# Prologue reordering: separate early load and transpose of the norm gain, with the other vector transposes, the x 1/rms chain and the lower-bound softmax moved into the first branch

A Trainium2 kernel in raw Bass, reviewed for correctness before it was run.

## The reference

~~~python
import jax, jax.numpy as jnp
from jax import lax
import numpy as np
D_MODEL = 4096
BATCH = 1
SEQ = 256
DEPTH = 1
HGRN_HEADS = 16
HGRN_KEY_DIM = 128
HGRN_VAL_DIM = 128
HGRN_KEY_WIDTH = HGRN_HEADS * HGRN_KEY_DIM
HGRN_VAL_WIDTH = HGRN_HEADS * HGRN_VAL_DIM
CHUNK = 64
CONV_WIDTH = 2048
CONV_GROUPS = 16
CONV_K = 3
SPLIT_SIZES = (
    HGRN_KEY_WIDTH,
    HGRN_KEY_WIDTH,
    HGRN_VAL_WIDTH,
    HGRN_VAL_WIDTH,
    CONV_WIDTH,
    CONV_WIDTH,
    CONV_WIDTH,
    CONV_WIDTH,
    D_MODEL,
    D_MODEL,
)
IN_COLS = sum(SPLIT_SIZES)
EPS = 1e-6
kernel_name = "hgrn2_shortconv_gated_hybrid"
def rmsnorm(x, w):
    xf = x.astype(jnp.float32)
    y = xf * lax.rsqrt(jnp.mean(xf * xf, axis=-1, keepdims=True) + EPS)
    return (y * w.astype(jnp.float32)).astype(x.dtype)
def hgrn2_chunkwise(q, log_f, k, v):
    bsz, t_len, n_heads, dk = q.shape
    dv = v.shape[-1]
    n_chunks = t_len // CHUNK
    def to_chunks(a):
        return a.reshape(bsz, n_chunks, CHUNK, n_heads, a.shape[-1]).transpose(1, 0, 3, 2, 4)
    causal = jnp.tril(jnp.ones((CHUNK, CHUNK), dtype=bool))[:, :, None]
    def step(state, inp):
        qc, gc, kc, vc = inp
        b = jnp.cumsum(gc, axis=2)
        o_inter = jnp.einsum('bhtd,bhde->bhte', qc * jnp.exp(b), state)
        diff = b[:, :, :, None, :] - b[:, :, None, :, :]
        decay = jnp.exp(jnp.where(causal, diff, -jnp.inf))
        scores = jnp.einsum('bhtd,bhsd,bhtsd->bhts', qc, kc, decay)
        o_intra = jnp.einsum('bhts,bhse->bhte', scores, vc)
        b_last = b[:, :, -1:, :]
        state = (jnp.exp(b_last[:, :, 0, :])[..., None] * state
                 + jnp.einsum('bhsd,bhse->bhde', kc * jnp.exp(b_last - b), vc))
        return state, o_inter + o_intra
    s0 = jnp.zeros((bsz, n_heads, dk, dv), jnp.float32)
    _, o = lax.scan(step, s0, (to_chunks(q), to_chunks(log_f), to_chunks(k), to_chunks(v)))
    return o.transpose(1, 0, 3, 2, 4).reshape(bsz, t_len, n_heads, dv)
def causal_depthwise_conv(u, w):
    rhs = w.reshape(CONV_K, 1, u.shape[-1]).astype(u.dtype)
    return lax.conv_general_dilated(
        u, rhs, window_strides=(1,), padding=[(CONV_K - 1, 0)],
        dimension_numbers=('NWC', 'WIO', 'NWC'), feature_group_count=u.shape[-1])
def setup_inputs(seed: int = 0) -> dict:
    key = jax.random.key(seed)
    ks = jax.random.split(key, 12)
    f32 = jnp.float32
    x = jax.random.normal(ks[0], (BATCH, SEQ, D_MODEL), f32)
    norm_w = 1.0 + 0.02 * jax.random.normal(ks[1], (DEPTH, D_MODEL), f32)
    w_in = jax.random.normal(ks[2], (DEPTH, D_MODEL, IN_COLS), f32) * D_MODEL ** -0.5
    lb_logits = 0.5 * jax.random.normal(ks[3], (DEPTH + 1, HGRN_KEY_WIDTH), f32)
    hgrn_norm_w = 1.0 + 0.02 * jax.random.normal(ks[4], (DEPTH, HGRN_VAL_DIM), f32)
    conv_w = jax.random.normal(ks[5], (DEPTH, CONV_K, CONV_WIDTH), f32) * CONV_K ** -0.5
    w_branch_a = jax.random.normal(ks[6], (DEPTH, HGRN_VAL_WIDTH, D_MODEL), f32) * HGRN_VAL_WIDTH ** -0.5
    w_branch_b = jax.random.normal(ks[7], (DEPTH, CONV_WIDTH, D_MODEL), f32) * CONV_WIDTH ** -0.5
    gate_bias = 0.01 * jax.random.normal(ks[8], (DEPTH, 2, D_MODEL), f32)
    w_out = jax.random.normal(ks[9], (DEPTH, D_MODEL, D_MODEL), f32) * D_MODEL ** -0.5
    final_norm_w = 1.0 + 0.02 * jax.random.normal(ks[10], (D_MODEL,), f32)
    return {"x": x, "norm_w": norm_w, "w_in": w_in, "lb_logits": lb_logits,
            "hgrn_norm_w": hgrn_norm_w, "conv_w": conv_w, "w_branch_a": w_branch_a,
            "w_branch_b": w_branch_b, "gate_bias": gate_bias, "w_out": w_out,
            "final_norm_w": final_norm_w}
def reference(x, norm_w, w_in, lb_logits, hgrn_norm_w, conv_w, w_branch_a,
              w_branch_b, gate_bias, w_out, final_norm_w):
    bsz, t_len, _ = x.shape
    f32 = jnp.float32
    lower_bounds = jnp.cumsum(jax.nn.softmax(lb_logits.astype(f32), axis=0), axis=0)
    split_points = list(np.cumsum(SPLIT_SIZES)[:-1])
    h = x
    for layer in range(DEPTH):
        u = rmsnorm(h, norm_w[layer])
        proj = jnp.einsum('btd,dc->btc', u, w_in[layer])
        (a_q, a_f, a_i, a_g, c_b, c_c, c_h, c_g, g_a, g_b) = jnp.split(proj, split_points, axis=-1)
        lb = lower_bounds[layer]
        f = lb + (1.0 - lb) * jax.nn.sigmoid(a_f.astype(f32))
        log_f = jnp.log(f)
        k = 1.0 - f
        hs = (bsz, t_len, HGRN_HEADS)
        o_a = hgrn2_chunkwise(a_q.astype(f32).reshape(hs + (HGRN_KEY_DIM,)),
                              log_f.reshape(hs + (HGRN_KEY_DIM,)),
                              k.reshape(hs + (HGRN_KEY_DIM,)),
                              a_i.astype(f32).reshape(hs + (HGRN_VAL_DIM,)))
        o_a = rmsnorm(o_a, hgrn_norm_w[layer]).reshape(bsz, t_len, HGRN_VAL_WIDTH).astype(x.dtype)
        y_a = o_a * jax.nn.silu(a_g)
        conv = causal_depthwise_conv(c_c * c_h, conv_w[layer])
        y_b = (c_b * conv) * jax.nn.silu(c_g)
        z_a = jnp.einsum('btc,cd->btd', y_a, w_branch_a[layer])
        z_b = jnp.einsum('btc,cd->btd', y_b, w_branch_b[layer])
        merged = (jax.nn.sigmoid(g_a + gate_bias[layer, 0]) * z_a
                  + jax.nn.sigmoid(g_b + gate_bias[layer, 1]) * z_b)
        h = h + jnp.einsum('btd,de->bte', merged, w_out[layer])
    return rmsnorm(h, final_norm_w)
_drawn_inputs = setup_inputs
def setup_inputs(seed=0):
    import zlib
    import numpy as np
    out = dict(_drawn_inputs(seed))
    spreads = {}
    factors = {'norm_w': 3.142, 'hgrn_norm_w': 64.0, 'gate_bias': 25.331, 'final_norm_w': 8.137}
    for name, (base, spread) in spreads.items():
        noise = np.random.default_rng([zlib.crc32(name.encode()), seed]).standard_normal(out[name].shape)
        drawn = base * np.exp(spread * noise) if base else spread * noise
        out[name] = __import__('jax').numpy.asarray(drawn.astype(out[name].dtype))
    for name, factor in factors.items():
        out[name] = (out[name] * factor).astype(out[name].dtype)
    return out
~~~

## The kernel before

This version passed the check below.

Parts that the change does not touch are left out, as marked.

~~~python
import concourse.bass as bass
from concourse import mybir
from contextlib import ExitStack
F32 = mybir.dt.float32
F32R = mybir.dt.float32r
U32 = mybir.dt.uint32
ALU = mybir.AluOpType
ACT = mybir.ActivationFunctionType
AX = mybir.AxisListType
P = 128
T = 256
D = 4096
KT = D // P
BW = 2048
KB = BW // P
GW = 256
KC = 4
RING = 4
CD, CB = KT // KC, KB // KC
NP = BW // GW
NG = D // GW
XW = KC * P
XC = 1024
EARLY = 2
SLOTS = 16
LEVELS = (1, 2, 4, 8, 16, 32, 64, 128)
EPS = 1e-6
A_Q, A_F, A_I, A_G, C_B, C_C, C_H, C_G = (BW * n for n in range(8))
G_A, G_B = 8 * BW, 8 * BW + D
HGRN_GROUPS = (A_F, A_Q, A_I, A_G)
CONV_GROUPS = (C_G, C_C, C_H, C_B)
X_AHEAD = ((4, 5), (6,), (7,), ())
TURNS_BRANCH = 4 * CD // RING
TURNS_MERGE = (2 * CD + 2 * CB) // RING
TURNS_OUT = 2 * CD // RING
CONV_TURN = NP * TURNS_BRANCH
MERGE_TURN = 2 * CONV_TURN
OUT_TURN = MERGE_TURN + NG * TURNS_MERGE
CONV_GROUP = 4 * NP
MERGE_GROUP = 2 * CONV_GROUP
OUT_GROUP = MERGE_GROUP + 4 * NG
def build(nc, x, norm_w, w_in, lb_logits, hgrn_norm_w, conv_w, w_branch_a, w_branch_b,
          gate_bias, w_out, final_norm_w, out):
    ctx = ExitStack()
    with ctx:
        def sb(name, shape, dt=F32):
            return ctx.enter_context(nc.sbuf_tensor(name, shape, dt))
        def at(name, shape, offset, dt=F32):
            return nc.alloc_sbuf_tensor_at(name, shape, dt, offset=offset)
        def sem(name):
            return ctx.enter_context(nc.semaphore(name))
        base = (nc.sbuf_base + 31) // 32 * 32
        region_u = base
        region_y = region_u + KT * 2 * T * 4
        region_m = region_y + 2 * KB * 2 * T * 4
        region_end = region_m + KT * T * 4
        ctx.enter_context(nc.sbuf_tensor("arena", [P, (region_end - nc.sbuf_base + 3) // 4], F32))
        U = at("U", [P, KT, 2 * T], region_u, F32R)
        Y = at("Y", [P, 2 * KB, 2 * T], region_y, F32R)
        XS = at("XS", [P, 2, D], region_y)
        H = at("H", [P, 2, D], region_y)
        XR = at("XR", [P, 2, D], region_y + 2 * D * 4)
        MRG = at("MRG", [P, KT, T], region_m)
        FW = at("FW", [P, D], region_m)
        SQA = at("SQA", [P, XW], region_m)
        SQD = at("SQD", [P, XW], region_m + 4 * XW)
        VEC1 = at("VEC1", [P, P], region_m + 8 * XW)
        VEC2 = at("VEC2", [P, P], region_m + 8 * XW + 4 * P)
        ONES = at("ONES", [P, P], region_m + 8 * XW + 8 * P)
        W2 = 2 * T
        names = ["F", "V", "G", "SF", "SG", "PRE", "K", "SUF"]
        F, V, G, SF, SG, PRE, K, SUF = [at(n, [P, W2], region_m + 4 * W2 * i)
                                        for i, n in enumerate(names)]
        QX = at("QX", [P, 4, 192], region_m + 4 * W2 * len(names))
        QC = at("QC", [P, W2], region_m + 4 * W2 * len(names))
        scr = region_m + 4 * W2 * len(names) + 16 * 192
        KL = at("KL", [P, 2, W2], scr)
        UP = at("UP", [P, 2, T + 2], scr)
        QR = at("QR", [P, 2, T], scr + 16 * T)
        AD = at("AD", [P, 4, P], scr + 24 * T)
        AO = at("AO", [P, 2, P], scr + 32 * T)
        O = at("O", [P, W2], scr + 36 * T)
        O2 = at("O2", [P, W2], scr + 44 * T)
        RAW = [sb(f"RAW{i}", [P, KC, GW]) for i in range(RING)]
        WS = [sb(f"WS{i}", [P, KC, 2 * GW], F32R) for i in range(RING)]
        SM = [sb(f"SM{i}", [P, 2, T]) for i in range(2)]
        GA, GB, Z = [sb(n, [P, W2]) for n in ("GA", "GB", "Z")]
        MASK = sb("MASK", [P, 6 * 64])
        IDN = sb("IDN", [P, P])
        RB = sb("RB", [P, T])
        VT1 = sb("VT1", [P, P])
        VT2 = sb("VT2", [P, 49])
        LB = sb("LB", [P, 16])
        OMLB = sb("OMLB", [P, 16])
        LT = sb("LT", [P, 48])
        SSQ = sb("SSQ", [P, 2, NG])
        ST = sb("ST", [P, 20])
        RS = sb("RS", [P, 5, 4])
        EPT = sb("EPT", [P, 1])
        NW, HW0 = VT1[:, 0:KT], VT2[:, 48:49]
        PS = [ctx.enter_context(nc.psum_tensor(f"PS{i}", [P, 2, 512], F32)) for i in range(2)]
        SC = [ctx.enter_context(nc.psum_tensor(f"SC{i}", [P, 512], F32)) for i in range(2)]
        OB = ctx.enter_context(nc.psum_tensor("OB", [P, 512], F32))
        SS = ctx.enter_context(nc.psum_tensor("SS", [P, 512], F32))
        XB = [b[:, 0:T] for b in (PS[1][:, 0, :], PS[1][:, 1, :], SC[0], SC[1], OB, SS)]
        EPS_WRITTEN, IDN_WRITTEN, N_CONSTS = 1, 3, 19
        raw_loaded = [sem(f"raw_loaded{i}") for i in range(RING)]
        hi_ready = sem("hi_ready")
        lo_ready = sem("lo_ready")
        w_used = sem("w_used")
        small_out = sem("small_out")
        drained = sem("drained")
        x_loaded = [sem(f"x_loaded{i}") for i in range(CD)]
        vec_loaded = sem("vec_loaded")
        consts = sem("consts")
        x_sq = sem("x_sq")
        x_var = sem("x_var")
        x_std = sem("x_std")
        x_rstd = sem("x_rstd")
        x_spread = sem("x_spread")
        vec_turned = sem("vec_turned")
        vec_out = sem("vec_out")
        lb_shift = sem("lb_shift")
        lb_exp = sem("lb_exp")
        lb_ready = sem("lb_ready")
        x_turned = sem("x_turned")
        u_hi = sem("u_hi")
        u_ready = sem("u_ready")
        gate_f = sem("gate_f")
        gate_g = sem("gate_g")
        level_ready = sem("level_ready")
# ... lines 132 to 137 left out
        y_ready = sem("y_ready")
        merge_gate = sem("merge_gate")
        merged = sem("merged")
        m_hi = sem("m_hi")
# ... lines 142 to 147 left out
        tail_rstd = sem("tail_rstd")
        out_dve = sem("out_dve")
        out_act = sem("out_act")
        stored = sem("stored")
        OUT_PIECES = [(0, 0, out_dve, 1), (1, 0, out_dve, 2), (0, 1, out_act, 1), (1, 1, out_dve, 3),
                      (0, 2, out_dve, 4), (1, 2, out_act, 2), (0, 3, out_dve, 5), (1, 3, out_act, 3)]
        block = ctx.enter_context(nc.Block())
        @block.sync
        def _(sp):
            def load_x(j):
                cols = slice(j * XW, (j + 1) * XW)
                sp.dma_start(XS[:, :, cols], x[0, :, cols].rearrange("(b p) c -> p b c", p=P)).then_inc(x_loaded[j], 16)
            def load(w, rows, col, turn, s, free=True):
                src = w[rows * KC * P:(rows + 1) * KC * P, bass.ds(col, GW)]
                if free:
                    sp.wait_ge(lo_ready, RING * turn + s - (RING - 1))
                sp.dma_start(RAW[s][:, :, :], src.rearrange("(k p) c -> p k c", p=P)).then_inc(raw_loaded[s], 16)
            def column(i, col):
                return i * GW + col if col else (i + 1) * GW - GW
            def branch(i, cols, turn0, first=False):
                for n, col in enumerate(cols):
                    col = column(i, col)
                    for c in range(CD):
                        if first and n == 0:
                            for j in ((c,) if c < RING else X_AHEAD[c - RING]):
                                load_x(j)
                        load(w_in[0], c, col, turn0 + TURNS_BRANCH * i + (n * CD + c) // RING, c % RING,
                             free=not (first and n == 0 and c < RING))
            branch(0, HGRN_GROUPS, 0, first=True)
            with sp.Fori(1, NP) as i:
                branch(i, HGRN_GROUPS, 0)
# ... lines 179 to 190 left out
            with sp.Fori(0, NG // 2) as i:
                for n in range(2):
# ... lines 193 to 195 left out
                    if n == 0:
                        sp.wait_ge(w_used, RING * OUT_TURN)
                        sp.wait_ge(m_ready, CD)
                    cols = bass.ds(col, GW)
                    sp.dma_start(XR[:, :, cols], x[0, :, cols].rearrange("(b p) c -> p b c", p=P)).then_inc(xr_loaded[n], 16)
                    sp.dma_start(FW[:, cols], final_norm_w[cols].partition_broadcast(P)).then_inc(xr_loaded[n], 16)
            for half, c, done, count in OUT_PIECES:
                sp.wait_ge(done, count)
                cols = slice(c * XC, (c + 1) * XC)
                sp.dma_start(out[0, half * P:(half + 1) * P, cols], H[:, half, cols]).then_inc(stored, 16)
            sp.wait_ge(stored, 16 * len(OUT_PIECES))
        @block.gpsimd
        def _(pool):
            pool.memset(EPT[:, :], EPS).then_inc(consts, 1)
            pool.memset(IDN[:, :], 0.0).then_inc(consts, 1)
            pool.wait_ge(consts, 2)
            pool.affine_select(out=IDN[:, :], in_=IDN[:, :], compare_op=ALU.not_equal, fill=1.0, base=0,
                               pattern=[[-1, P]], channel_multiplier=1).then_inc(consts, 1)
            pool.memset(MASK[:, :], 1.0).then_inc(consts, 1)
            pool.memset(ONES[:, :], 1.0).then_inc(consts, 1)
            pool.memset(AD[:, :, :], 0.0).then_inc(consts, 1)
            pool.memset(KL[:, :, :], 0.0).then_inc(consts, 1)
            pool.wait_ge(consts, 7)
            for n, m in enumerate(LEVELS[:6]):
                v = MASK[:, n * 64:(n + 1) * 64].rearrange("p (j r) -> p j r", r=m)
                pool.affine_select(out=v, in_=v, compare_op=ALU.is_ge, fill=0.0, base=0,
                                   pattern=[[-2 * m, 64 // m], [0, m]], channel_multiplier=1).then_inc(consts, 1)
                pool.wait_ge(consts, 8 + 2 * n)
                pool.affine_select(out=v, in_=v, compare_op=ALU.is_ge, fill=0.0, base=m - 1,
                                   pattern=[[2 * m, 64 // m], [0, m]], channel_multiplier=-1).then_inc(consts, 1)
        @block.scalar
        def _(act):
            act.dma_start(VEC1[0:32, :], norm_w.rearrange("a (k p) -> (a k) p", p=P)).then_inc(vec_loaded, 16)
            act.dma_start(VEC1[32:64, :], lb_logits.rearrange("a (k p) -> (a k) p", p=P)).then_inc(vec_loaded, 16)
            act.dma_start(VEC1[64:128, :], gate_bias.rearrange("a b (k p) -> (a b k) p", p=P)).then_inc(vec_loaded, 16)
            act.dma_start(VEC2[0:48, :], conv_w.rearrange("a b (k p) -> (a b k) p", p=P)).then_inc(vec_loaded, 16)
            act.dma_start(VEC2[48:49, :], hgrn_norm_w).then_inc(vec_loaded, 16)
            act.wait_ge(consts, EPS_WRITTEN)
            act.activation(ST[:, 19:20], EPT[:, :], ACT.Sqrt)
            def hi(turn, s, free=True):
                act.wait_ge(raw_loaded[s], turn * 16 + 16)
                if free:
                    act.wait_ge(w_used, RING * turn + s - (RING - 1))
                act.activation(WS[s][:, :, 0:GW], RAW[s][:, :, :], ACT.Copy).then_inc(hi_ready, 1)
            def small_half(group, chunks, par, free=True, positions=False):
                act.wait_ge(w_used, chunks)
                if free:
                    act.wait_ge(drained, group - 1)
                if positions:
                    for b in range(2):
                        op = act.activation(SM[par][:, b, :], PS[par][:, b, T:2 * T], ACT.Copy, scale=ST[:, 12 + b:13 + b])
                    op.then_inc(small_out, 1)
                else:
                    act.activation(SM[par][:, :, :], PS[par][:, :, T:2 * T], ACT.Copy).then_inc(small_out, 1)
            act.wait_ge(vec_out, 1)
            for c in range(CD):
                for k in range(KC * c, KC * (c + 1)):
                    act.wait_ge(x_turned, k + 1)
                    act.activation(U[:, k, 0:T], XB[k % len(XB)], ACT.Copy, scale=NW[:, k:k + 1]).then_inc(u_hi, 1)
                hi(c // RING, c % RING, free=c >= RING)
                act.wait_ge(x_loaded[c], 16)
                act.drain()
                act.activation(SQA[:, :], XS[:, 0, c * XW:(c + 1) * XW], ACT.Square,
                               accum_out=SSQ[:, 0, c:c + 1]).then_inc(x_sq, 1)
            act.wait_ge(x_var, 1)
            act.activation(ST[:, 10:12], ST[:, 8:10], ACT.Sqrt, bias=EPT[:, :], scale=1.0 / D).then_inc(x_std, 1)
            act.wait_ge(lb_shift, 1)
            act.activation(LT[:, 0:32], LT[:, 0:32], ACT.Exp).then_inc(lb_exp, 1)
            def attention(a, slot):
                if slot == 1:
                    act.wait_ge(drained, 4 * a + 4)
                    act.activation(SG[:, :], G[:, :], ACT.Sigmoid).then_inc(gate_g, 1)
                if slot == 11:
                    act.wait_ge(o_done, a + 1)
                    for g in range(4):
                        act.activation(O2[:, g * P:(g + 1) * P], OB[:, g * P:(g + 1) * P], ACT.Square,
                                       accum_out=RS[:, 4, g:g + 1])
                    act.drain()
                    act.activation(RS[:, 0, :], RS[:, 4, :], ACT.Sqrt, bias=EPT[:, :],
                                   scale=1.0 / P).then_inc(std_ready, 1)
            def gates(i):
                for h in range(2):
                    one = bass.ds(i * 2 + h, 1)
                    act.activation(PRE[:, h * T:(h + 1) * T], SF[:, h * T:(h + 1) * T], ACT.Identity,
                                   scale=OMLB[:, one], bias=LB[:, one])
                act.drain()
                act.activation(K[:, :], PRE[:, :], ACT.Copy, scale=-1.0, bias=1.0).then_inc(gate_f, 1)
            def branch(i, turn0, group0, a=None, first=False, is_conv=False):
                for slot in range(SLOTS):
                    for c in (2 * slot, 2 * slot + 1):
                        if not (first and slot < EARLY):
                            hi(turn0 + TURNS_BRANCH * i + c // RING + 1, c % RING)
                    if a is not None:
                        attention(a, slot)
                    if slot == 5:
                        act.wait_ge(drained, group0 + 4 * i + 1)
                        op = act.activation(SF[:, :], F[:, :], ACT.Sigmoid)
                        if is_conv:
                            op.then_inc(gate_f, 1)
                    if slot == 14 and not is_conv:
                        act.drain()
                        if a is None:
                            act.wait_ge(lb_ready, 1)
                        else:
                            act.wait_ge(level_ready, 8 * a + 8)
                        gates(i)
                    if slot % 4 == 3:
                        n = slot // 4
                        small_half(group0 + 4 * i + n, RING * (turn0 + TURNS_BRANCH * i) + CD * (n + 1), n % 2, free=not (first and n < 2), positions=n == 2 and not is_conv)
            branch(0, 0, 0, first=True)
            with act.Fori(1, NP) as i:
                branch(i, 0, 0, a=i - 1)
# ... lines 308 to 310 left out
            def merge(i, last=False):
                turn = MERGE_TURN + TURNS_MERGE * i + 1
                group = MERGE_GROUP + 4 * i
                chunks = RING * (MERGE_TURN + TURNS_MERGE * i)
                for c in range(2 * CD + 2 * CB):
                    hi(turn + c // RING, c % RING)
                    if c in (CD + 2, 2 * CD + 2):
                        n = c // CD - 1
                        act.wait_ge(drained, group + n + 1)
                        for t in range(2):
                            gate = (GA, GB)[n][:, t * T:(t + 1) * T]
                            act.activation(gate, gate, ACT.Sigmoid,
                                           bias=VT1[:, bass.ds(i * 2 + (64 + n * KT + t), 1)]).then_inc(merge_gate, 1)
                    if c == CD - 1:
                        small_half(group, chunks + c + 1, 0)
                    if c == 2 * CD - 1:
                        small_half(group + 1, chunks + c + 1, 1)
                    if last and c > 2 * CD:
                        split_merged(c - 2 * CD - 1)
                    if c == 2 * CD + CB - 1:
                        small_half(group + 2, chunks + c + 1, 0)
                    if c == 2 * CD + 2 * CB - 1:
# ... lines 333 to 341 left out
            def output(i, last=False):
                for n in range(2):
# ... lines 344 to 349 left out
                    for b in range(2):
                        act.activation(SM[n][:, b, :], (GA, GB)[n][:, b * T:(b + 1) * T], ACT.Square,
                                       accum_out=SSQ[:, b, bass.ds(i * 2 + n, 1)]).then_inc(h_sq, 1)
            with act.Fori(0, NG // 2 - 1) as i:
                output(i)
            output(NG // 2 - 1, last=True)
            act.wait_ge(tail_var, 1)
            act.activation(ST[:, 10:12], ST[:, 8:10], ACT.Sqrt, bias=EPT[:, :], scale=1.0 / D).then_inc(tail_std, 1)
            act.wait_ge(tail_rstd, 1)
            for half, c, done, _ in OUT_PIECES:
                if done is out_act:
                    piece = H[:, half, c * XC:(c + 1) * XC]
                    act.activation(piece, piece, ACT.Copy, scale=ST[:, 12 + half:13 + half]).then_inc(out_act, 1)
        @block.vector
        def _(dve):
            channels, positions = "1/rms in the free axis", "1/rms on the partitions"
            def after():
                dve.drain()
            def rstd(r, std, var, tmp):
                dve.reciprocal(r, std)
                after()
                dve.tensor_tensor(tmp, r, r, ALU.mult)
                after()
                dve.tensor_tensor(tmp, tmp, var, ALU.mult)
                after()
                dve.tensor_scalar(tmp, tmp, -0.5, 1.5, ALU.mult, ALU.add)
                after()
                return dve.tensor_tensor(r, r, tmp, ALU.mult)
            dve.wait_ge(vec_turned, 1)
            dve.tensor_copy(VT1[:, :], SC[0][:, 0:P])
            dve.tensor_copy(VT2[:, :], SC[0][:, P:P + 49]).then_inc(vec_out, 1)
            after()
            def lo(turn, s):
                dve.wait_ge(hi_ready, RING * turn + s + 1)
                dve.tensor_tensor(WS[s][:, :, GW:2 * GW], RAW[s][:, :, :], WS[s][:, :, 0:GW],
                                  ALU.subtract).then_inc(lo_ready, 1)
            for c in range(CD):
                for k in range(KC * c, KC * (c + 1)):
                    dve.wait_ge(u_hi, k + 1)
                    dve.scalar_tensor_tensor(U[:, k, T:2 * T], XB[k % len(XB)], NW[:, k:k + 1], U[:, k, 0:T],
                                             ALU.mult, ALU.subtract).then_inc(u_ready, 1)
                lo(c // RING, c % RING)
                piece = XS[:, 1, c * XW:(c + 1) * XW]
                dve.wait_ge(x_loaded[c], 16)
                dve.tensor_tensor_reduce(out=SQD[:, :], in0=piece, in1=piece, scale=1.0, scalar=0.0,
                                         op0=ALU.mult, op1=ALU.add, accum_out=SSQ[:, 1, c:c + 1])
                after()
            dve.wait_ge(x_sq, CD)
            dve.tensor_reduce(ST[:, 8:10], SSQ[:, :, 0:CD], AX.X, ALU.add).then_inc(x_var, 1)
            after()
            dve.tensor_scalar(ST[:, 14:16], ST[:, 8:10], 1.0 / D, EPS, ALU.mult, ALU.add)
            dve.wait_ge(x_std, 1)
            after()
            rstd(ST[:, 12:14], ST[:, 10:12], ST[:, 14:16], ST[:, 16:18])
            after()
            for b in range(2):
                op = dve.tensor_scalar(GA[:, b * P:(b + 1) * P], IDN[:, :], ST[:, 12 + b:13 + b], None, ALU.mult)
            op.then_inc(x_rstd, 1)
            dve.tensor_tensor(LT[:, 32:48], VT1[:, 32:48], VT1[:, 48:64], ALU.max)
            after()
            dve.tensor_tensor(LT[:, 0:16], VT1[:, 32:48], LT[:, 32:48], ALU.subtract)
            dve.tensor_tensor(LT[:, 16:32], VT1[:, 48:64], LT[:, 32:48], ALU.subtract).then_inc(lb_shift, 1)
            dve.wait_ge(consts, N_CONSTS)
            dve.wait_ge(lb_exp, 1)
            dve.tensor_tensor(LT[:, 32:48], LT[:, 0:16], LT[:, 16:32], ALU.add)
            after()
            dve.reciprocal(LT[:, 32:48], LT[:, 32:48])
            after()
            dve.tensor_tensor(LB[:, :], LT[:, 0:16], LT[:, 32:48], ALU.mult)
            after()
            dve.tensor_scalar(OMLB[:, :], LB[:, :], -1.0, 1.0, ALU.mult, ALU.add).then_inc(lb_ready, 1)
            def drain_group(dst, group, par, norm=None):
                big, small = PS[par][:, :, 0:T], SM[par][:, :, :]
                if dst.shape[1] == 4:
                    dst = dst.rearrange("p (t h) x -> p t h x", t=2)
                    big, small = [v.rearrange("p t (h x) -> p t h x", h=2) for v in (big, small)]
                dve.wait_ge(small_out, group + 1)
                if norm is positions:
                    for b in range(2):
                        op = dve.scalar_tensor_tensor(dst[:, b, :], big[:, b, :], ST[:, 12 + b:13 + b],
                                                      small[:, b, :], ALU.mult, ALU.add)
                elif norm is channels:
                    dve.tensor_tensor(small, big, small, ALU.add)
                    after()
                    factor = RB[:, :].unsqueeze(1).broadcast_to([P, 2, T])
# ... lines 435 to 437 left out
                else:
                    op = dve.tensor_tensor(dst, big, small, ALU.add)
                op.then_inc(drained, 1)
            def pair(t):
                return t[:, :].rearrange("p (t n) -> p t n", t=2)
            def store_y(y, kt):
                ys = Y[:, bass.ds(kt, 2), :]
                dve.tensor_copy(ys[:, :, 0:T], y)
                after()
                dve.tensor_tensor(ys[:, :, T:2 * T], y, ys[:, :, 0:T], ALU.subtract).then_inc(y_ready, 1)
            def halves(t, m):
                v = t.rearrange("p (n two m) -> p n two m", two=2, m=m)
# ... lines 450 to 479 left out
            def consume(a, n):
                m = LEVELS[n]
                if m == P:
                    dve.tensor_copy(AO[:, :, :], SC[n % 2][:, 0:T].rearrange("p (h t) -> p h t", h=2)).then_inc(level_read, 1)
                    return
                after()
                if m == P // 2:
                    dve.tensor_copy(AD[0:m, :, m:P], SC[n % 2][0:m, 0:T].rearrange("p (g t) -> p g t", g=4)).then_inc(level_read, 1)
                    return
                dst = AD[:, :, :].rearrange("p g (j two r) -> p g j two r", two=2, r=m)[:, :, :, 1, :]
# ... lines 490 to 530 left out
            def conv(i, slot):
# ... lines 532 to 538 left out
                if slot == 13:
                    for j in range(3):
                        for t in range(2):
                            tap = VT2[:, bass.ds(i * 2 + (16 * j + t), 1)]
                            acc = K[:, t * T:(t + 1) * T]
                            if j == 0:
                                dve.tensor_scalar(acc, UP[:, t, j:T + j], tap, None, ALU.mult)
                            else:
                                dve.scalar_tensor_tensor(acc, UP[:, t, j:T + j], tap, acc, ALU.mult, ALU.add)
                        after()
            def branch(i, turn0, group0, a=None, first=False, is_conv=False):
                for slot in range(SLOTS):
                    for c in (2 * slot, 2 * slot + 1):
                        if a is not None and c == 2 * slot + 1 and 2 <= slot < 10:
                            dve.wait_ge(level_done, 8 * a + slot - 1)
                        if not (first and slot < EARLY):
                            lo(turn0 + TURNS_BRANCH * i + c // RING + 1, c % RING)
                    if a is not None:
                        attention(a, slot)
                    if is_conv:
                        conv(i, slot)
                    if slot % 4 == 3:
                        n = slot // 4
                        after()
                        if n == 2 and a is not None:
                            dve.wait_ge(o_done, a + 1)
                        if first and n == 0:
                            dve.wait_ge(x_spread, 1)
                            dve.tensor_copy(RB[:, :], SC[0][:, 0:T])
                            after()
                        q = pair(QC) if is_conv else QX[:, :, 0:P]
                        drain_group((pair(F), q, pair(V), pair(G))[n], group0 + 4 * i + n, n % 2,
                                    norm=positions if n == 2 and not is_conv else channels)
                        after()
                if is_conv:
                    dve.tensor_tensor(K[:, :], K[:, :], G[:, :], ALU.mult)
                    after()
# ... lines 576 to 578 left out
                    after()
            branch(0, 0, 0, first=True)
            with dve.Fori(1, NP) as i:
                branch(i, 0, 0, a=i - 1)
# ... lines 583 to 585 left out
            def split_merged(n):
                dve.wait_ge(m_hi, n + 1)
                k = slice(KC * n, KC * (n + 1))
                dve.tensor_tensor(U[:, k, T:2 * T], MRG[:, k, :], U[:, k, 0:T], ALU.subtract).then_inc(m_ready, 1)
            def merge(i, last=False):
                turn = MERGE_TURN + TURNS_MERGE * i + 1
                group = MERGE_GROUP + 4 * i
                out2 = MRG[:, bass.ds(i * 2, 2), :]
                for c in range(2 * CD + 2 * CB):
# ... lines 595 to 601 left out
                    if c == 2 * CD + CB - 1:
                        drain_group(pair(Z), group + 2, 0)
                        after()
                        dve.wait_ge(merge_gate, 4 * i + 2)
                        dve.tensor_tensor(out2, pair(GA), pair(Z), ALU.mult)
                        after()
                drain_group(pair(Z), group + 3, 1)
                after()
                dve.wait_ge(merge_gate, 4 * i + 4)
                dve.tensor_tensor(Z[:, :], GB[:, :], Z[:, :], ALU.mult)
                after()
                dve.tensor_tensor(out2, out2, pair(Z), ALU.add).then_inc(merged, 1)
                after()
            with dve.Fori(0, NG - 1) as i:
                merge(i)
            merge(NG - 1, last=True)
            split_merged(CD - 1)
            def output(i, first=False, last=False):
                for n in range(2):
                    for c in range(CD if not (last and n == 1) else RING):
# ... lines 622 to 628 left out
                    dve.wait_ge(xr_loaded[n], i * 32 + 32)
                    dve.tensor_tensor(h, h, XR[:, :, cols], ALU.add).then_inc(h_ready, 1)
                    after()
                    fw = FW[:, cols].unsqueeze(1).broadcast_to([P, 2, GW])
                    dve.tensor_tensor(H[:, :, cols], h, fw, ALU.mult)
            output(0, first=True)
            with dve.Fori(1, NG // 2 - 1) as i:
                output(i)
            output(NG // 2 - 1, last=True)
            dve.wait_ge(h_sq, 2 * NG)
            dve.tensor_reduce(ST[:, 8:10], SSQ[:, :, :], AX.X, ALU.add).then_inc(tail_var, 1)
            after()
            dve.tensor_scalar(ST[:, 14:16], ST[:, 8:10], 1.0 / D, EPS, ALU.mult, ALU.add)
            dve.wait_ge(tail_std, 1)
            after()
            rstd(ST[:, 12:14], ST[:, 10:12], ST[:, 14:16], ST[:, 16:18]).then_inc(tail_rstd, 1)
            after()
            for half, c, done, _ in OUT_PIECES:
                if done is out_dve:
                    piece = H[:, half, c * XC:(c + 1) * XC]
                    dve.tensor_scalar(piece, piece, ST[:, 12 + half:13 + half], None, ALU.mult).then_inc(out_dve, 1)
        @block.tensor
        def _(pe):
            pe.wait_ge(consts, IDN_WRITTEN)
            pe.wait_ge(vec_loaded, 80)
            pe.transpose(SC[0][:, 0:P], VEC1[:, :], IDN[:, :])
            pe.transpose(SC[0][:, P:P + 49], VEC2[0:49, :], IDN[0:49, 0:49]).then_inc(vec_turned, 1)
            pe.wait_ge(vec_out, 1)
            def turn_x(k):
                if k % KC == 0:
                    pe.wait_ge(x_loaded[k // KC], 16)
                if k >= len(XB):
                    pe.wait_ge(u_ready, k - len(XB) + 1)
                for b in range(2):
                    op = pe.transpose(XB[k % len(XB)][:, b * P:(b + 1) * P], XS[:, b, k * P:(k + 1) * P], IDN[:, :])
                op.then_inc(x_turned, 1)
            for k in range(KC):
                turn_x(k)
            def split_product(bank, stat_hi, stat_lo, both, first, last):
                def with_lo(stop):
                    return pe.matmul(bank[:, T:2 * T], stat_lo, both[:, 0:T], start=False, stop=stop,
                                     skip_group_check=True)
                if not first:
                    with_lo(False)
                op = pe.matmul(bank, stat_hi, both, start=first, stop=last, skip_group_check=True)
                return with_lo(False) if first else op
            def channels(par, s, rhs, k0, n_tiles):
                for k in range(KC):
# ... lines 677 to 688 left out
            def attention(a, c):
# ... lines 690 to 717 left out
                if c == 27:
                    pe.wait_ge(o_ready, a + 1)
                    for g in range(4):
                        op = pe.transpose(SS[:, g * P:(g + 1) * P], O[:, g * P:(g + 1) * P], IDN[:, :])
                    op.then_inc(o_turned, 1)
            def group(turn, n0, n_chunks, mode, operand, k_start, par, gidx, free=True, u_wait=None, a=None):
                if free:
                    pe.wait_ge(drained, gidx - 1)
                for c in range(n_chunks):
                    if u_wait is not None and u_wait[0] is u_ready:
                        for k in range(KC * (c + 1), min(KC * (c + 2), KT)):
                            turn_x(k)
                    if u_wait is not None:
                        pe.wait_ge(u_wait[0], u_wait[1] * (c + 1))
                    at_chunk = n0 + c
                    pe.wait_ge(lo_ready, RING * (turn + at_chunk // RING) + at_chunk % RING + 1)
                    op = mode(par, at_chunk % RING, operand[:, k_start:k_start + n_chunks * KC, :], c * KC,
                              n_chunks * KC)
                    op.then_inc(w_used, 1)
                    if a is not None:
                        attention(a, at_chunk)
                    if u_wait is None and not free and n0 == CD and c == 0:
                        pe.wait_ge(x_rstd, 1)
                        pe.matmul(SC[0][:, 0:T], ONES[:, :], GA[:, 0:T], start=True, stop=True).then_inc(x_spread, 1)
            def branch(i, turn0, group0, modes, a=None, first=False):
                for n in range(4):
                    group(turn0 + TURNS_BRANCH * i, n * CD, CD, modes[n], U, 0, n % 2, group0 + 4 * i + n,
                          free=not (first and n < 2), u_wait=(u_ready, KC) if first and n == 0 else None, a=a)
            hgrn = (channels, channels, positions, channels)
            branch(0, 0, 0, hgrn, first=True)
            with pe.Fori(1, NP) as i:
                branch(i, 0, 0, hgrn, a=i - 1)
# ... lines 750 to 752 left out
            with pe.Fori(0, NG) as i:
# ... lines 754 to 758 left out
                group(turn, 2 * CD + CB, CB, channels, Y, KB, 1, g + 3)
            def output(i, first=False):
                for n in range(2):
                    group(OUT_TURN + TURNS_OUT * i, n * CD, CD, positions, U, 0, n, OUT_GROUP + 2 * i + n,
                          u_wait=(m_ready, 1) if first and n == 0 else None)
            output(0, first=True)
            with pe.Fori(1, NG // 2) as i:
                output(i)
_INS = ["x", "norm_w", "w_in", "lb_logits", "hgrn_norm_w", "conv_w", "w_branch_a", "w_branch_b",
        "gate_bias", "w_out", "final_norm_w"]
def kernel(**inputs):
# ... lines 770 to 775 left out
    for name in _INS:
        a = np.ascontiguousarray(inputs[name])
        arrays[f"in_{name}"] = a
        args.append(nc.dram_tensor(f"in_{name}", a.shape, mb.dt.from_np(a.dtype), kind="ExternalInput").ap())
    out = nc.dram_tensor("out_dram", (1, T, D), F32, kind="ExternalOutput").ap()
# ... lines 781 to 784 left out
~~~

## The change

The change shortens the path from launch to the first projection matmul. Only the `norm_w` gain is needed to build `U`, so it gets its own tile `VEC0`, goes first on the sync queue, and is turned into `PS[0]` and copied to `NW`. The remaining vectors (`lb_logits`, `gate_bias`, `conv_w`, `hgrn_norm_w`) are turned into `SC[1]` during the second group of the first branch. The 1/rms work runs at slot 3 and the lower-bound softmax at slot 6, ahead of their first uses.

~~~diff
--- before.py
+++ after.py
@@ -66,8 +66,9 @@
         SQD = at("SQD", [P, XW], region_m + 4 * XW)
         VEC1 = at("VEC1", [P, P], region_m + 8 * XW)
         VEC2 = at("VEC2", [P, P], region_m + 8 * XW + 4 * P)
         ONES = at("ONES", [P, P], region_m + 8 * XW + 8 * P)
+        VEC0 = at("VEC0", [KT, P], region_m + 8 * XW + 12 * P)
         W2 = 2 * T
         names = ["F", "V", "G", "SF", "SG", "PRE", "K", "SUF"]
         F, V, G, SF, SG, PRE, K, SUF = [at(n, [P, W2], region_m + 4 * W2 * i)
                                         for i, n in enumerate(names)]
@@ -87,18 +88,19 @@
         GA, GB, Z = [sb(n, [P, W2]) for n in ("GA", "GB", "Z")]
         MASK = sb("MASK", [P, 6 * 64])
         IDN = sb("IDN", [P, P])
         RB = sb("RB", [P, T])
-        VT1 = sb("VT1", [P, P])
+        NW = sb("NW", [P, KT])
+        VT1 = sb("VT1", [P, 96])
         VT2 = sb("VT2", [P, 49])
         LB = sb("LB", [P, 16])
         OMLB = sb("OMLB", [P, 16])
         LT = sb("LT", [P, 48])
         SSQ = sb("SSQ", [P, 2, NG])
         ST = sb("ST", [P, 20])
         RS = sb("RS", [P, 5, 4])
         EPT = sb("EPT", [P, 1])
-        NW, HW0 = VT1[:, 0:KT], VT2[:, 48:49]
+        HW0 = VT2[:, 48:49]
         PS = [ctx.enter_context(nc.psum_tensor(f"PS{i}", [P, 2, 512], F32)) for i in range(2)]
         SC = [ctx.enter_context(nc.psum_tensor(f"SC{i}", [P, 512], F32)) for i in range(2)]
         OB = ctx.enter_context(nc.psum_tensor("OB", [P, 512], F32))
         SS = ctx.enter_context(nc.psum_tensor("SS", [P, 512], F32))
@@ -110,17 +112,19 @@
         w_used = sem("w_used")
         small_out = sem("small_out")
         drained = sem("drained")
         x_loaded = [sem(f"x_loaded{i}") for i in range(CD)]
+        gain_loaded = sem("gain_loaded")
+        gain_turned = sem("gain_turned")
+        gain_out = sem("gain_out")
         vec_loaded = sem("vec_loaded")
         consts = sem("consts")
         x_sq = sem("x_sq")
         x_var = sem("x_var")
         x_std = sem("x_std")
         x_rstd = sem("x_rstd")
         x_spread = sem("x_spread")
         vec_turned = sem("vec_turned")
-        vec_out = sem("vec_out")
         lb_shift = sem("lb_shift")
         lb_exp = sem("lb_exp")
         lb_ready = sem("lb_ready")
         x_turned = sem("x_turned")
@@ -153,8 +157,9 @@
                       (0, 2, out_dve, 4), (1, 2, out_act, 2), (0, 3, out_dve, 5), (1, 3, out_act, 3)]
         block = ctx.enter_context(nc.Block())
         @block.sync
         def _(sp):
+            sp.dma_start(VEC0[:, :], norm_w.rearrange("a (k p) -> (a k) p", p=P)).then_inc(gain_loaded, 16)
             def load_x(j):
                 cols = slice(j * XW, (j + 1) * XW)
                 sp.dma_start(XS[:, :, cols], x[0, :, cols].rearrange("(b p) c -> p b c", p=P)).then_inc(x_loaded[j], 16)
             def load(w, rows, col, turn, s, free=True):
@@ -224,11 +229,10 @@
                 pool.affine_select(out=v, in_=v, compare_op=ALU.is_ge, fill=0.0, base=m - 1,
                                    pattern=[[2 * m, 64 // m], [0, m]], channel_multiplier=-1).then_inc(consts, 1)
         @block.scalar
         def _(act):
-            act.dma_start(VEC1[0:32, :], norm_w.rearrange("a (k p) -> (a k) p", p=P)).then_inc(vec_loaded, 16)
-            act.dma_start(VEC1[32:64, :], lb_logits.rearrange("a (k p) -> (a k) p", p=P)).then_inc(vec_loaded, 16)
-            act.dma_start(VEC1[64:128, :], gate_bias.rearrange("a b (k p) -> (a b k) p", p=P)).then_inc(vec_loaded, 16)
+            act.dma_start(VEC1[0:32, :], lb_logits.rearrange("a (k p) -> (a k) p", p=P)).then_inc(vec_loaded, 16)
+            act.dma_start(VEC1[32:96, :], gate_bias.rearrange("a b (k p) -> (a b k) p", p=P)).then_inc(vec_loaded, 16)
             act.dma_start(VEC2[0:48, :], conv_w.rearrange("a b (k p) -> (a b k) p", p=P)).then_inc(vec_loaded, 16)
             act.dma_start(VEC2[48:49, :], hgrn_norm_w).then_inc(vec_loaded, 16)
             act.wait_ge(consts, EPS_WRITTEN)
             act.activation(ST[:, 19:20], EPT[:, :], ACT.Sqrt)
@@ -246,9 +250,9 @@
                         op = act.activation(SM[par][:, b, :], PS[par][:, b, T:2 * T], ACT.Copy, scale=ST[:, 12 + b:13 + b])
                     op.then_inc(small_out, 1)
                 else:
                     act.activation(SM[par][:, :, :], PS[par][:, :, T:2 * T], ACT.Copy).then_inc(small_out, 1)
-            act.wait_ge(vec_out, 1)
+            act.wait_ge(gain_out, 1)
             for c in range(CD):
                 for k in range(KC * c, KC * (c + 1)):
                     act.wait_ge(x_turned, k + 1)
                     act.activation(U[:, k, 0:T], XB[k % len(XB)], ACT.Copy, scale=NW[:, k:k + 1]).then_inc(u_hi, 1)
@@ -256,12 +260,8 @@
                 act.wait_ge(x_loaded[c], 16)
                 act.drain()
                 act.activation(SQA[:, :], XS[:, 0, c * XW:(c + 1) * XW], ACT.Square,
                                accum_out=SSQ[:, 0, c:c + 1]).then_inc(x_sq, 1)
-            act.wait_ge(x_var, 1)
-            act.activation(ST[:, 10:12], ST[:, 8:10], ACT.Sqrt, bias=EPT[:, :], scale=1.0 / D).then_inc(x_std, 1)
-            act.wait_ge(lb_shift, 1)
-            act.activation(LT[:, 0:32], LT[:, 0:32], ACT.Exp).then_inc(lb_exp, 1)
             def attention(a, slot):
                 if slot == 1:
                     act.wait_ge(drained, 4 * a + 4)
                     act.activation(SG[:, :], G[:, :], ACT.Sigmoid).then_inc(gate_g, 1)
@@ -286,8 +286,14 @@
                         if not (first and slot < EARLY):
                             hi(turn0 + TURNS_BRANCH * i + c // RING + 1, c % RING)
                     if a is not None:
                         attention(a, slot)
+                    if first and slot == 3:
+                        act.wait_ge(x_var, 1)
+                        act.activation(ST[:, 10:12], ST[:, 8:10], ACT.Sqrt, bias=EPT[:, :], scale=1.0 / D).then_inc(x_std, 1)
+                    if first and slot == 6:
+                        act.wait_ge(lb_shift, 1)
+                        act.activation(LT[:, 0:32], LT[:, 0:32], ACT.Exp).then_inc(lb_exp, 1)
                     if slot == 5:
                         act.wait_ge(drained, group0 + 4 * i + 1)
                         op = act.activation(SF[:, :], F[:, :], ACT.Sigmoid)
                         if is_conv:
@@ -319,9 +325,9 @@
                         act.wait_ge(drained, group + n + 1)
                         for t in range(2):
                             gate = (GA, GB)[n][:, t * T:(t + 1) * T]
                             act.activation(gate, gate, ACT.Sigmoid,
-                                           bias=VT1[:, bass.ds(i * 2 + (64 + n * KT + t), 1)]).then_inc(merge_gate, 1)
+                                           bias=VT1[:, bass.ds(i * 2 + (32 + n * KT + t), 1)]).then_inc(merge_gate, 1)
                     if c == CD - 1:
                         small_half(group, chunks + c + 1, 0)
                     if c == 2 * CD - 1:
                         small_half(group + 1, chunks + c + 1, 1)
@@ -374,11 +380,10 @@
                 after()
                 dve.tensor_scalar(tmp, tmp, -0.5, 1.5, ALU.mult, ALU.add)
                 after()
                 return dve.tensor_tensor(r, r, tmp, ALU.mult)
-            dve.wait_ge(vec_turned, 1)
-            dve.tensor_copy(VT1[:, :], SC[0][:, 0:P])
-            dve.tensor_copy(VT2[:, :], SC[0][:, P:P + 49]).then_inc(vec_out, 1)
+            dve.wait_ge(gain_turned, 1)
+            dve.tensor_copy(NW[:, :], PS[0][:, 0, 0:KT]).then_inc(gain_out, 1)
             after()
             def lo(turn, s):
                 dve.wait_ge(hi_ready, RING * turn + s + 1)
                 dve.tensor_tensor(WS[s][:, :, GW:2 * GW], RAW[s][:, :, :], WS[s][:, :, 0:GW],
@@ -393,32 +398,38 @@
                 dve.wait_ge(x_loaded[c], 16)
                 dve.tensor_tensor_reduce(out=SQD[:, :], in0=piece, in1=piece, scale=1.0, scalar=0.0,
                                          op0=ALU.mult, op1=ALU.add, accum_out=SSQ[:, 1, c:c + 1])
                 after()
-            dve.wait_ge(x_sq, CD)
-            dve.tensor_reduce(ST[:, 8:10], SSQ[:, :, 0:CD], AX.X, ALU.add).then_inc(x_var, 1)
-            after()
-            dve.tensor_scalar(ST[:, 14:16], ST[:, 8:10], 1.0 / D, EPS, ALU.mult, ALU.add)
-            dve.wait_ge(x_std, 1)
-            after()
-            rstd(ST[:, 12:14], ST[:, 10:12], ST[:, 14:16], ST[:, 16:18])
-            after()
-            for b in range(2):
-                op = dve.tensor_scalar(GA[:, b * P:(b + 1) * P], IDN[:, :], ST[:, 12 + b:13 + b], None, ALU.mult)
-            op.then_inc(x_rstd, 1)
-            dve.tensor_tensor(LT[:, 32:48], VT1[:, 32:48], VT1[:, 48:64], ALU.max)
-            after()
-            dve.tensor_tensor(LT[:, 0:16], VT1[:, 32:48], LT[:, 32:48], ALU.subtract)
-            dve.tensor_tensor(LT[:, 16:32], VT1[:, 48:64], LT[:, 32:48], ALU.subtract).then_inc(lb_shift, 1)
-            dve.wait_ge(consts, N_CONSTS)
-            dve.wait_ge(lb_exp, 1)
-            dve.tensor_tensor(LT[:, 32:48], LT[:, 0:16], LT[:, 16:32], ALU.add)
-            after()
-            dve.reciprocal(LT[:, 32:48], LT[:, 32:48])
-            after()
-            dve.tensor_tensor(LB[:, :], LT[:, 0:16], LT[:, 32:48], ALU.mult)
-            after()
-            dve.tensor_scalar(OMLB[:, :], LB[:, :], -1.0, 1.0, ALU.mult, ALU.add).then_inc(lb_ready, 1)
+            def x_rms():
+                dve.wait_ge(x_sq, CD)
+                dve.tensor_reduce(ST[:, 8:10], SSQ[:, :, 0:CD], AX.X, ALU.add).then_inc(x_var, 1)
+                after()
+                dve.tensor_scalar(ST[:, 14:16], ST[:, 8:10], 1.0 / D, EPS, ALU.mult, ALU.add)
+                dve.wait_ge(x_std, 1)
+                after()
+                rstd(ST[:, 12:14], ST[:, 10:12], ST[:, 14:16], ST[:, 16:18])
+                after()
+                for b in range(2):
+                    op = dve.tensor_scalar(GA[:, b * P:(b + 1) * P], IDN[:, :], ST[:, 12 + b:13 + b], None, ALU.mult)
+                op.then_inc(x_rstd, 1)
+            def lower_bounds():
+                dve.wait_ge(vec_turned, 1)
+                dve.tensor_copy(VT1[:, :], SC[1][:, 0:96])
+                dve.tensor_copy(VT2[:, :], SC[1][:, 96:145])
+                after()
+                dve.tensor_tensor(LT[:, 32:48], VT1[:, 0:16], VT1[:, 16:32], ALU.max)
+                after()
+                dve.tensor_tensor(LT[:, 0:16], VT1[:, 0:16], LT[:, 32:48], ALU.subtract)
+                dve.tensor_tensor(LT[:, 16:32], VT1[:, 16:32], LT[:, 32:48], ALU.subtract).then_inc(lb_shift, 1)
+                dve.wait_ge(consts, N_CONSTS)
+                dve.wait_ge(lb_exp, 1)
+                dve.tensor_tensor(LT[:, 32:48], LT[:, 0:16], LT[:, 16:32], ALU.add)
+                after()
+                dve.reciprocal(LT[:, 32:48], LT[:, 32:48])
+                after()
+                dve.tensor_tensor(LB[:, :], LT[:, 0:16], LT[:, 32:48], ALU.mult)
+                after()
+                dve.tensor_scalar(OMLB[:, :], LB[:, :], -1.0, 1.0, ALU.mult, ALU.add).then_inc(lb_ready, 1)
             def drain_group(dst, group, par, norm=None):
                 big, small = PS[par][:, :, 0:T], SM[par][:, :, :]
                 if dst.shape[1] == 4:
                     dst = dst.rearrange("p (t h) x -> p t h x", t=2)
@@ -552,8 +563,10 @@
                         if a is not None and c == 2 * slot + 1 and 2 <= slot < 10:
                             dve.wait_ge(level_done, 8 * a + slot - 1)
                         if not (first and slot < EARLY):
                             lo(turn0 + TURNS_BRANCH * i + c // RING + 1, c % RING)
+                    if first and slot == 6:
+                        lower_bounds()
                     if a is not None:
                         attention(a, slot)
                     if is_conv:
                         conv(i, slot)
@@ -562,8 +575,9 @@
                         after()
                         if n == 2 and a is not None:
                             dve.wait_ge(o_done, a + 1)
                         if first and n == 0:
+                            x_rms()
                             dve.wait_ge(x_spread, 1)
                             dve.tensor_copy(RB[:, :], SC[0][:, 0:T])
                             after()
                         q = pair(QC) if is_conv else QX[:, :, 0:P]
@@ -649,12 +663,10 @@
                     dve.tensor_scalar(piece, piece, ST[:, 12 + half:13 + half], None, ALU.mult).then_inc(out_dve, 1)
         @block.tensor
         def _(pe):
             pe.wait_ge(consts, IDN_WRITTEN)
-            pe.wait_ge(vec_loaded, 80)
-            pe.transpose(SC[0][:, 0:P], VEC1[:, :], IDN[:, :])
-            pe.transpose(SC[0][:, P:P + 49], VEC2[0:49, :], IDN[0:49, 0:49]).then_inc(vec_turned, 1)
-            pe.wait_ge(vec_out, 1)
+            pe.wait_ge(gain_loaded, 16)
+            pe.transpose(PS[0][:, 0, 0:KT], VEC0[:, :], IDN[0:KT, 0:KT]).then_inc(gain_turned, 1)
             def turn_x(k):
                 if k % KC == 0:
                     pe.wait_ge(x_loaded[k // KC], 16)
                 if k >= len(XB):
@@ -735,9 +747,13 @@
                               n_chunks * KC)
                     op.then_inc(w_used, 1)
                     if a is not None:
                         attention(a, at_chunk)
-                    if u_wait is None and not free and n0 == CD and c == 0:
+                    if u_wait is None and not free and c == 1:
+                        pe.wait_ge(vec_loaded, 64)
+                        pe.transpose(SC[1][:, 0:96], VEC1[0:96, :], IDN[0:96, 0:96])
+                        pe.transpose(SC[1][:, 96:145], VEC2[0:49, :], IDN[0:49, 0:49]).then_inc(vec_turned, 1)
+                        pe.wait_ge(consts, N_CONSTS)
                         pe.wait_ge(x_rstd, 1)
                         pe.matmul(SC[0][:, 0:T], ONES[:, :], GA[:, 0:T], start=True, stop=True).then_inc(x_spread, 1)
             def branch(i, turn0, group0, modes, a=None, first=False):
                 for n in range(4):
~~~

## The check

The check is the build for the chip, then a run in the instruction-level simulator with its race detector on. The run must end, and the outputs must be finite and agree with the reference within bounds. The ways it can end:

A. it passes
B. a data race: two accesses to the same memory (SBUF, PSUM or DRAM) that nothing orders, a PSUM bank conflict among them
C. a semaphore race: a wait that different increments can meet, or an increment or clear that is not ordered with a wait and can change what the wait sees
D. deadlock or hang: instructions wait on each other for ever, whether the build finds the cycle, the simulator stops, or the run times out
E. NaN or inf turns up in an output or on the way
F. wrong values: finite, but they differ from the reference by more than the check allows
G. a read of memory that was never written or still holds another tile's data, or an access out of bounds
H. the build refuses the kernel: no space, an operand or instruction that the hardware rules do not allow, or a check of the builder such as low-precision accumulation
I. the chip stops the program with an error

## The review, before the run

**Deadlock (moved waits).** `hi` and `lo` in `branch` run one ring ahead, so slot s handles chunks 2s+4 and 2s+5. The prologue covers chunks 0 to 7.

- ACT slot 3 does `hi` for chunks 10 and 11. Chunk 11 needs `w_used` 8, which is group 0 complete and depends only on prologue work. ACT then waits `x_var`.
- DVE slot 3 does `lo` for 10 and 11, needing `hi_ready` 12, already given. It raises `x_var`, gets `x_std`, raises `x_rstd` and waits `x_spread`.
- PE reaches its `x_rstd` wait after chunk 9. That chunk needs `lo_ready` 10, given by DVE in slot 2.
- ACT's `small_half` for group 0 needs only `w_used` 8. Its slot 4 needs `w_used` 10, raised before PE stops on `x_rstd`. Its slot 5 `hi` needs chunks 10 and 11, which have `lo_ready` 12 once PE resumes.
- At slot 6, ACT `hi` 16 and 17 need `w_used` 14, and chunks 12 and 13 have `lo` from DVE slot 4. DVE does `lo` 16 and 17, then raises `lb_shift`; ACT answers `lb_exp`.
- `lb_ready` comes at slot 6 and is wanted at slot 14. No cycle.

**Counts.** `vec_loaded` now has four DMAs and PE waits 64, which is all of them. `gain_loaded` has one DMA and a wait of 16. `consts` is 7+12=19. The new PE test `not free and c == 1` with `u_wait is None` holds only for n=1 of the first branch, because n=0 passes `u_wait`. This rests on the hidden merge groups keeping `free=True`, as the visible one does.

**PSUM.** `PS[0]` is not among the `XB` buffers, so `turn_x` may run while DVE copies `NW`. Group 0 overwrites `PS[0]` only after `u_ready` 4, which DVE raises after the copy and `after()`.

`SC[1]` is `XB[3]`. PE has waited `u_ready` 32 in chunk 7 of group 0, so ACT and DVE are finished with it. The next writer is attention in the second trip. The first chunk of that trip needs `lo_ready` 33, after DVE's slot 6 read. `SC[0]` is guarded likewise. No accumulation group is open in either bank, so clearing written-bits there is harmless.

**Arena aliases.** `VEC0` starts at 4096+1536=5632 bytes and ends at 6144. `G` spans 4096 to 6144 and `SF` starts at 6144. `G` is first written in slot 15, after DVE has waited `gain_turned`, `x_spread` and `vec_turned`, so all reads of `VEC0`, `VEC1`, `VEC2` and `ONES` are over. `F` overlays `SQA`; its slot 3 drain follows `x_rms`, which waits `x_sq` 8. `V` overlays `SQD`, DVE's own.

**ONES ordering.** Previously DVE's `N_CONSTS` wait preceded the `lo` that PE needed for chunk 8. That wait has moved to slot 6, so PE needs its own. The change adds `pe.wait_ge(consts, N_CONSTS)` before the matmul. DVE's read of `IDN` is ordered through `gain_turned`, since PE waited `IDN_WRITTEN`.

**Readers without `vec_out`.** ACT and DVE get `NW` through `gain_out` and `after()`. `VT1` and `VT2` are copied and drained before `lb_shift`, which ACT waits, so ACT's merge bias read is ordered. `ST[:, 12:14]` is ready before `drained` 1, which ACT waits before the positions `small_half`.

**Indices and legality.** `VEC1` rows 0:32 hold `lb_logits` and 32:96 hold `gate_bias`. Reads use 0:16, 16:32 and `32 + n * KT + t`, reaching at most column 95. `VT2` keeps 49 columns from 96:145. Each transpose reads only loaded rows, with a matching identity square. `NW` plus the smaller `VT1` take the same 512 bytes as before.

**Numerics.** The arithmetic is unchanged; only its place moved.

**Least trusted place.** PE's block at `c == 1`, which sits between two engines' mid-slot handshakes; the trace above closes it.

A 0.91, B 0.03, C 0.01, D 0.02, E 0.005, F 0.01, G 0.01, H 0.004, I 0.001

Forecast: A.

## The result

The version passed the check.

## An earlier try

An earlier version of this change failed with a data race:

~~~text
PsumBankConflict: PSUM bank conflict (core 0): PE WRITE(SC0) and the earlier DVE READ(SC0) both use PSUM bank 4, partitions 0-31, and nothing orders them: the earlier instruction is DVE instruction #1 and engine PE is only synchronized with DVE instructions through #0. Two engines may not access one 2048-byte PSUM bank within the same 32-partition quadrant at the same time, reads included and whether or not their bytes overlap (here partitions 0-127 on DVE and 0-127 on PE): the bank is one single-ported RAM per partition and the hardware does not arbitrate. On trn2 the NEFF runs to completion and NRT reports TRAINIUM_NC_ERROR_TYPE_PSUM_COLLISION (NRT_EXEC_COMPLETED_WITH_ERR, code 1004), a colliding read can return corrupted data and a colliding Activation or DVE write is mostly dropped; measured for every pairing of a PE write, an Activation read or write and a DVE read or write in one block, clean across quadrants and across banks. Order the two with a semaphore wait, or put them on different banks. (neuron-cc's scheduler fences such pairs, in a pass concourse does not run; Tile serializes the accesses to each PSUM bank.)
[cut]
~~~

From that version to this one:

~~~diff
--- before.py
+++ after.py
@@ -376,19 +376,19 @@
                 after()
                 dve.tensor_tensor(tmp, r, r, ALU.mult)
                 after()
                 dve.tensor_tensor(tmp, tmp, var, ALU.mult)
                 after()
                 dve.tensor_scalar(tmp, tmp, -0.5, 1.5, ALU.mult, ALU.add)
                 after()
                 return dve.tensor_tensor(r, r, tmp, ALU.mult)
             dve.wait_ge(gain_turned, 1)
-            dve.tensor_copy(NW[:, :], SC[0][:, 0:KT]).then_inc(gain_out, 1)
+            dve.tensor_copy(NW[:, :], PS[0][:, 0, 0:KT]).then_inc(gain_out, 1)
             after()
             def lo(turn, s):
                 dve.wait_ge(hi_ready, RING * turn + s + 1)
                 dve.tensor_tensor(WS[s][:, :, GW:2 * GW], RAW[s][:, :, :], WS[s][:, :, 0:GW],
                                   ALU.subtract).then_inc(lo_ready, 1)
             for c in range(CD):
                 for k in range(KC * c, KC * (c + 1)):
                     dve.wait_ge(u_hi, k + 1)
                     dve.scalar_tensor_tensor(U[:, k, T:2 * T], XB[k % len(XB)], NW[:, k:k + 1], U[:, k, 0:T],
@@ -659,19 +659,19 @@
             after()
             for half, c, done, _ in OUT_PIECES:
                 if done is out_dve:
                     piece = H[:, half, c * XC:(c + 1) * XC]
                     dve.tensor_scalar(piece, piece, ST[:, 12 + half:13 + half], None, ALU.mult).then_inc(out_dve, 1)
         @block.tensor
         def _(pe):
             pe.wait_ge(consts, IDN_WRITTEN)
             pe.wait_ge(gain_loaded, 16)
-            pe.transpose(SC[0][:, 0:KT], VEC0[:, :], IDN[0:KT, 0:KT]).then_inc(gain_turned, 1)
+            pe.transpose(PS[0][:, 0, 0:KT], VEC0[:, :], IDN[0:KT, 0:KT]).then_inc(gain_turned, 1)
             def turn_x(k):
                 if k % KC == 0:
                     pe.wait_ge(x_loaded[k // KC], 16)
                 if k >= len(XB):
                     pe.wait_ge(u_ready, k - len(XB) + 1)
                 for b in range(2):
                     op = pe.transpose(XB[k % len(XB)][:, b * P:(b + 1) * P], XS[:, b, k * P:(k + 1) * P], IDN[:, :])
                 op.then_inc(x_turned, 1)
             for k in range(KC):
@@ -746,18 +746,19 @@
                     op = mode(par, at_chunk % RING, operand[:, k_start:k_start + n_chunks * KC, :], c * KC,
                               n_chunks * KC)
                     op.then_inc(w_used, 1)
                     if a is not None:
                         attention(a, at_chunk)
                     if u_wait is None and not free and c == 1:
                         pe.wait_ge(vec_loaded, 64)
                         pe.transpose(SC[1][:, 0:96], VEC1[0:96, :], IDN[0:96, 0:96])
                         pe.transpose(SC[1][:, 96:145], VEC2[0:49, :], IDN[0:49, 0:49]).then_inc(vec_turned, 1)
+                        pe.wait_ge(consts, N_CONSTS)
                         pe.wait_ge(x_rstd, 1)
                         pe.matmul(SC[0][:, 0:T], ONES[:, :], GA[:, 0:T], start=True, stop=True).then_inc(x_spread, 1)
             def branch(i, turn0, group0, modes, a=None, first=False):
                 for n in range(4):
                     group(turn0 + TURNS_BRANCH * i, n * CD, CD, modes[n], U, 0, n % 2, group0 + 4 * i + n,
                           free=not (first and n < 2), u_wait=(u_ready, KC) if first and n == 0 else None, a=a)
             hgrn = (channels, channels, positions, channels)
             branch(0, 0, 0, hgrn, first=True)
             with pe.Fori(1, NP) as i:
~~~

## Which parts matter

Each of these was run through the same check:

- the change without its part at lines 260 to 323 (from `act.wait_ge(x_var, 1)`) of the kernel before: was refused by the build ("IndexError: For AP AP { tensor: Py(0x7f03ef40f7e0), offset: Int(0), ap: BoxedI64Pairs([[96, 128], [1, 96]]), const_val: None, runtime_checks: RuntimeChecks(None), dep_tracking_offset: None }, index DynSlice(start=RuntimeValue(val=BinaryOp(left=RuntimeValue(val=BinaryOp(left=RuntimeValue(val=RegisterHandles(handles=(RegisterHandle(name="Activation_Activation___fori_2026_i_snap_2029", engine=Activation),)), min_val=0, max_val=14, guaranteed_mod_val=0, out_of_modulus=1), right=RuntimeValue(val=2, min_val=2, max_val=2, guaranteed_mod_val=0, out_of_modulus=2)")

## Why

**Gain bank.** `XB` is made of the two banks of `PS[1]`, then `SC[0]`, `SC[1]`, `OB` and `SS`. `turn_x` waits on DVE only from k = 6 on (`if k >= len(XB)`), so the first six calls, of two transposes each, run with no DVE wait, and k = 2 writes `SC[0]`.

The kernel before protected its vector reads with `pe.wait_ge(vec_out, 1)`. The change removes that wait and gives PE no wait on `gain_out`.

The earlier try still turned the gain into `SC[0]`. The detector reported `PE WRITE(SC0) and the earlier DVE READ(SC0)`, with PE "only synchronized with DVE instructions through #0". The message does not name the PE write; by code order the first candidate is `turn_x(2)`.

In this version the gain goes to `PS[0][:, 0, 0:KT]`, a bank outside `XB`. Its next writer is chunk 0 of the first group, behind a wait for `u_ready` 4. DVE raises that count after the `NW` copy and its `after()`.

**`ONES`.** The pool engine writes `ONES`, and PE at its start waits for `consts` only up to `IDN_WRITTEN`, which is 3. Before the change, DVE waited `N_CONSTS` ahead of the `lo` for chunk 8, and PE needed that `lo` before the spread matmul.

That DVE wait now sits in `lower_bounds()` at slot 6, after the matmul, so PE has its own `pe.wait_ge(consts, N_CONSTS)`. In the code shown, nothing else orders the memset before the read. A version lacking only this line was not run: it came in with the bank move, and the earlier try's message, as far as it is printed, concerns only the bank.

**Handshake at slot 3.** In code order ACT does `hi` for chunks 10 and 11, then waits `x_var`. DVE does `lo` for 10 and 11, then raises `x_var` and waits `x_std`, then `x_spread`. PE raises `w_used` for chunk 9, then waits `x_rstd`. Chunk 9 needs `lo_ready` 10, given by DVE in slot 2, so the chain closes.

Suppose the ACT part had stayed in the prologue. ACT would wait `x_var` before its `hi` for chunk 8, while DVE would need that `hi` in slot 2, before `x_rms()`: a deadlock (not run). Placing the `Sqrt` after ACT's `drained` wait in slot 5 would also hang, since DVE needs `x_std` before it drains group 0 (not run).

**`SC[1]`.** The late transposes follow PE's wait for `u_ready` 32 in chunk 7, so both readers of `XB[3]` are done. DVE copies the result at slot 6. A PE write in the next trip lies behind the `lo` of chunk 32, which DVE issues in slot 14.

**Arena.** `VEC0` covers bytes 5632 to 6144, inside `G` (4096 to 6144). `G` is first written in slot 15, after DVE has waited `gain_turned`, `x_spread` and `vec_turned`.

**`VT1` columns.** `VT1` shrank to 96 columns and the part of the bias index added to `i * 2` became `32 + n * KT + t`. The largest index is 30 + 32 + 32 + 1 = 95. The run without the ACT part at lines 260 to 323 kept the base of 64, and the build refused it with an `IndexError` on an access pattern of 96 columns.

That refusal shows the index must move with the layout. It stopped at the build, so it says nothing about the moved ACT waits in the same part.

**Not settled.** The left-out attention and merge lines are not shown; the pass covers them only as a whole. No run shows whether the prologue became shorter.

## On a chip

The simulator pass shows neither a run nor a timing on a chip. By the code, the first branch now runs `Sqrt`, `Sigmoid`, then `Exp`, with another `Sigmoid` in the next trip; the Trainium skill's page "ScalarE: Activation LUTs" puts each switch to a different table set at about 2.7 µs, so the gain in time is open. The PSUM page says real collisions can give wrong data and status 1004, so the bank orders matter there too, but nothing shown ran them on hardware.

## The review in hindsight

The forecast was right. The deciding step was "`PS[0]` is not among the `XB` buffers, so `turn_x` may run while DVE copies `NW`", followed by the wait on `u_ready` 4 before group 0 overwrites the bank. That is the very point on which the earlier try failed, when the gain still sat in `SC[0]`.

The second strong step was to ask who still orders `ONES` once DVE's `N_CONSTS` wait has moved past the matmul, and to find PE's new wait. The column count, "reaching at most column 95", matches what the build enforced in the run with a part left out.

The slot 3 trace put each engine's work before its wait in code order, and it holds on checking. One phrase is loose: `hi_ready` 12 is "already given" only in the sense that ACT raises it before its `x_var` wait, which is all the argument needs.

The place named as least trusted was the block at `c == 1`. The race shown by the earlier try was in the gain's bank, which the review had closed separately.

## What to carry to other kernels

When a change removes a wait, list everything that wait ordered, including the next write to the same PSUM bank by code that looks unrelated. Before a short-lived result goes without a wait of its own, check which engine next reads or writes its bank, and which wait orders that access after the read. When a wait moves later on one engine, look for other engines that relied on it through a chain and check whether each now needs its own. When a tile is narrowed, recompute the largest index of every dynamic slice into it.
